# A change to a kernel

A Trainium2 kernel in Tile. Each change is traced through the code before it is run; then its result is given, and at the end why.

## The inputs

From the reference program:

~~~python
D_MODEL = 2048
BATCH = 1
SEQ = 128
DEPTH = 2
DEC_BATCH = 1
DEC_SEQ = 512
PAST_LEN = 256
GRID_W = 64
N_MIXERS = 2
N_ATTN_LAYERS = (DEPTH + 1) // 2
N_LRU_LAYERS = DEPTH // 2
HEAD_DIM = 128
N_HEADS = D_MODEL // HEAD_DIM
N_KV_HEADS = N_HEADS // 4
Q_PER_KV = N_HEADS // N_KV_HEADS
ATTN_WIDTH = N_HEADS * HEAD_DIM
KV_WIDTH = N_KV_HEADS * HEAD_DIM
AXIS_DIM = HEAD_DIM // 2
ROPE_THETA = 10000.0
Q_BLOCK = 128
LRU_WIDTH = D_MODEL
LRU_BLOCKS = 8
LRU_BLOCK_DIM = LRU_WIDTH // LRU_BLOCKS
CONV_WIDTH = 4
CONV_LEFT = (CONV_WIDTH - 1) // 2
CONV_RIGHT = CONV_WIDTH - 1 - CONV_LEFT
RG_C = 8.0
EPS = 1e-6
kernel_name = 'hybrid_dit_gqa_rglru_step'
F32 = jnp.float32
_drawn_inputs = setup_inputs
def setup_inputs(seed: int = 0) -> dict:
    key = jax.random.key(seed)
    ks = jax.random.split(key, 24)
    def nrm(k, shape, std):
        return std * jax.random.normal(k, shape, F32)
    a0 = jax.random.uniform(ks[22], (N_LRU_LAYERS, 2, LRU_WIDTH), F32, minval=0.9, maxval=0.999)
    s = a0 ** (1.0 / RG_C)
    lru_lambda = jnp.log(s) - jnp.log1p(-s)
    in_w = ATTN_WIDTH + 2 * KV_WIDTH + ATTN_WIDTH
    return {
        'x_prompt': nrm(ks[0], (BATCH, SEQ, D_MODEL), 1.0),
        'x_sample': nrm(ks[1], (DEC_BATCH, DEC_SEQ, D_MODEL), 1.0),
        'c': nrm(ks[2], (DEC_BATCH, D_MODEL), 1.0),
        'cache_k': nrm(ks[3], (DEC_BATCH, N_ATTN_LAYERS, PAST_LEN, N_KV_HEADS, HEAD_DIM), 1.0),
        'cache_v': nrm(ks[4], (DEC_BATCH, N_ATTN_LAYERS, PAST_LEN, N_KV_HEADS, HEAD_DIM), 1.0),
        'state_lru': nrm(ks[5], (DEC_BATCH, N_LRU_LAYERS, 2, LRU_WIDTH), 0.5),
        'c_ctx': nrm(ks[6], (D_MODEL,), 1.0),
        'w_mod': nrm(ks[7], (DEPTH, D_MODEL, 3 * D_MODEL), 0.5 * D_MODEL ** -0.5),
        'b_mod': nrm(ks[8], (DEPTH, 3 * D_MODEL), 0.01),
        'g_pre': 1.0 + nrm(ks[9], (DEPTH, D_MODEL), 0.05),
        'g_post': 1.0 + nrm(ks[10], (DEPTH, D_MODEL), 0.05),
        'w_in_attn': nrm(ks[11], (N_ATTN_LAYERS, D_MODEL, in_w), D_MODEL ** -0.5),
        'q_norm': 1.0 + nrm(ks[12], (N_ATTN_LAYERS, HEAD_DIM), 0.05),
        'k_norm': 1.0 + nrm(ks[13], (N_ATTN_LAYERS, HEAD_DIM), 0.05),
        'w_out_attn': nrm(ks[14], (N_ATTN_LAYERS, ATTN_WIDTH, D_MODEL), ATTN_WIDTH ** -0.5),
        'w_in_lru': nrm(ks[15], (N_LRU_LAYERS, D_MODEL, 2 * LRU_WIDTH), D_MODEL ** -0.5),
        'conv_w': nrm(ks[16], (N_LRU_LAYERS, CONV_WIDTH, LRU_WIDTH), CONV_WIDTH ** -0.5),
        'conv_b': nrm(ks[17], (N_LRU_LAYERS, LRU_WIDTH), 0.01),
        'w_rg_a': nrm(ks[18], (N_LRU_LAYERS, 2, LRU_BLOCKS, LRU_BLOCK_DIM, LRU_BLOCK_DIM), LRU_BLOCK_DIM ** -0.5),
        'b_rg_a': nrm(ks[19], (N_LRU_LAYERS, 2, LRU_WIDTH), 0.01),
        'w_rg_x': nrm(ks[20], (N_LRU_LAYERS, 2, LRU_BLOCKS, LRU_BLOCK_DIM, LRU_BLOCK_DIM), LRU_BLOCK_DIM ** -0.5),
        'b_rg_x': nrm(ks[21], (N_LRU_LAYERS, 2, LRU_WIDTH), 0.01),
        'lru_lambda': lru_lambda,
        'w_out_lru': nrm(ks[23], (N_LRU_LAYERS, LRU_WIDTH, D_MODEL), LRU_WIDTH ** -0.5),
    }
def setup_inputs(seed=0):
    import zlib
    import numpy as np
    out = dict(_drawn_inputs(seed))
    spreads = {}
    factors = {'g_post': 2.7, 'q_norm': 8.0, 'b_rg_a': 38.689, 'b_rg_x': 8.0}
    for name, (base, spread) in spreads.items():
        noise = np.random.default_rng([zlib.crc32(name.encode()), seed]).standard_normal(out[name].shape)
        drawn = base * np.exp(spread * noise) if base else spread * noise
        out[name] = __import__('jax').numpy.asarray(drawn.astype(out[name].dtype))
    for name, factor in factors.items():
        out[name] = (out[name] * factor).astype(out[name].dtype)
    return out
~~~

## The kernel

This version passes the check below.

~~~python
import math
from contextlib import ExitStack
import concourse.bass as bass
import concourse.tile as tile
from concourse import mybir
from concourse.masks import make_identity
from concourse._compat import with_exitstack
F32 = mybir.dt.float32
F32R = mybir.dt.float32r
BF16 = mybir.dt.bfloat16
AF = mybir.ActivationFunctionType
ALU = mybir.AluOpType
AX = mybir.AxisListType
PSUM = bass.MemoryType.PSUM
D = 2048
KT = 16
NL = 512
NP = 128
TW = 644
TH = TW // 2
PO = 514
TE = PO + NP
TOFF = [0, 128, 256, 384, PO]
PAIRS = [(0, 1), (2, 3), (4,)]
NH = 16
NKV = 4
HD = 128
EPS = 1e-6
QSCALE = HD ** -0.5
NORM = "dadad"
AHEAD = 3
QV = (1, 2, 3)
QO = (2, 2, 3)
PB = 4
GATE2 = (1, 2, 5)
GATE1 = (3, 4, 5, 6)
NB1 = 2
LAST = [[(0, 1)], [(2, 3), (4,)]]
@with_exitstack
def hybrid_step(ctx: ExitStack, tc: tile.TileContext, i, o):
    nc = tc.nc
    V, S, G, PE, SY = nc.vector, nc.scalar, nc.gpsimd, nc.tensor, nc.sync
    mult, add, sub = ALU.mult, ALU.add, ALU.subtract
    def pool(name, bufs, space=None, stack=None):
        kw = {} if space is None else {"space": space}
        return (stack or ctx).enter_context(
            tc.tile_pool(name=name, bufs=bufs, reuse_waits="tile", **kw))
    cst = pool("cst", 1)
    actp = pool("actp", 1)
    rawp = pool("rawp", 4)
    ring = pool("ring", 3)
    small = pool("small", 2)
    pss = ExitStack()
    ps = pool("psA", 2, PSUM, stack=pss)
    psG = pool("psG", 1, PSUM, stack=pss)
    g_s = [tc.dram_tile([128, TW], F32, name=f"g_s{h}") for h in range(NH)]
    q_s = tc.dram_tile([NL + NP, D], F32, name="q_s")
    k_s = tc.dram_tile([NL + NP, 512], F32, name="k_s")
    v_s = tc.dram_tile([NL + NP, 512], F32, name="v_s")
    x1_s = [tc.dram_tile([128, D], F32, name=f"x1_s{m}") for m in range(5)]
    y_s = [tc.dram_tile([128, TW], F32, name=f"y_s{k}") for k in range(KT)]
    def ps1():
        return ps.tile([128, 512], F32, name="p1", tag="p1")
    def psd():
        return ps.tile([128, 2, 512], F32, name="pd", tag="pd")
    hi = actp.tile([128, KT, TW], F32R, name="hi")
    lo = actp.tile([128, KT, TW], F32R, name="lo")
    for t in (hi, lo):
        for a, b in ((NL, PO), (TE, TW)):
            G.memset(t[:, :, a:b].bitcast(F32), 0.0)
    ident = cst.tile([128, 128], F32, name="ident")
    make_identity(nc, ident)
    ones = cst.tile([128, 128], F32R, name="ones")
    V.memset(ones.bitcast(F32), 1.0)
    sel = cst.tile([128, 2, 2], F32R, name="sel")
    V.memset(sel.bitcast(F32), 0.0)
    for c in range(2):
        V.memset(sel[:, c, c:c + 1].bitcast(F32), 1.0)
    sel4 = cst.tile([128, 2], F32, name="sel4")
    V.tensor_reduce(sel4, ident.rearrange("p (j q) -> p q j", q=32)[:, :2], axis=AX.X, op=add)
    def load_cols(name, parts, n_cols=128):
        rows = cst.tile([128, 128], F32, name="vr", tag="vr", bufs=2)
        r = 0
        for ap in parts:
            n = ap.shape[0]
            SY.dma_start(rows[r:r + n], ap)
            r += n
        p = ps1()
        PE.transpose(p[:, :r], rows[:r], ident[:r, :r])
        t = cst.tile([128, n_cols], F32, name=name)
        V.tensor_copy(t[:, :r], p[:, :r])
        return t
    def fold(ap):
        return ap.rearrange("(a f) -> a f", f=128)
    def fold2(ap):
        return ap.rearrange("l (a f) -> (l a) f", f=128)
    VD = load_cols("VD", [fold(i["c"][0]), fold(i["c_ctx"])], 32)
    cT = cst.tile([128, KT, 2], F32, name="cT")
    sg = small.tile([128, 32], F32, name="sg", tag="sg")
    S.activation(sg, VD, AF.Sigmoid)
    V.tensor_tensor(cT.rearrange("p k c -> p c k"), VD.rearrange("p (c k) -> p c k", c=2),
                    sg.rearrange("p (c k) -> p c k", c=2), op=mult)
    ce = cst.tile([128, 32], F32, name="ce")
    ct = cst.tile([128, 32], F32, name="ct")
    def lam_setup():
        lam = VC[:, 64:96]
        n = small.tile([128, 32], F32, name="ln", tag="l0")
        e = small.tile([128, 32], F32, name="le", tag="l1")
        w = small.tile([128, 32], F32, name="lw", tag="l2")
        p = small.tile([128, 32], F32, name="lp", tag="l3")
        V.tensor_scalar(n, lam, -1.0, None, op0=mult)
        V.tensor_tensor(n, n, lam, op=ALU.max)
        S.activation(e, n, AF.Exp, scale=-1.0)
        V.tensor_scalar(w, e, 2.0, None, op0=add)
        V.reciprocal(w, w)
        V.tensor_tensor(w, w, e, op=mult)
        V.tensor_tensor(e, w, w, op=mult)
        V.tensor_scalar(p, e, 1.0 / 19, 1.0 / 17, op0=mult, op1=add)
        for j in (15, 13, 11, 9, 7, 5, 3, 1):
            V.tensor_tensor(p, p, e, op=mult)
            V.tensor_scalar(p, p, 1.0 / j, None, op0=add)
        V.tensor_tensor(p, p, w, op=mult)
        V.tensor_scalar(n, lam, 0.0, None, op0=ALU.min)
        V.scalar_tensor_tensor(n, p, -2.0, n, op0=mult, op1=add)
        V.tensor_scalar(ce, n, 8.0, None, op0=mult)
        V.tensor_scalar(ct, n, -4.0, None, op0=mult)
    def rstd_of(ss, n, count, tag):
        v = small.tile([128, n], F32, name="rv", tag=tag + "v")
        r = small.tile([128, n], F32, name="rr", tag=tag + "r")
        a = small.tile([128, n], F32, name="ra", tag=tag + "a")
        V.tensor_scalar(v, ss, 1.0 / count, EPS, op0=mult, op1=add)
        S.activation(a, v, AF.Sqrt)
        V.reciprocal(r, a)
        V.tensor_tensor(a, v, r, op=mult)
        V.tensor_tensor(a, a, r, op=mult)
        V.tensor_scalar(a, a, -0.5, 1.5, op0=mult, op1=add)
        V.tensor_tensor(r, r, a, op=mult)
        return r
    shift = [cst.tile([128, KT, 2], F32, name=f"shift{l}") for l in range(2)]
    scale = [cst.tile([128, KT, 2], F32, name=f"scale{l}") for l in range(2)]
    def load_w(w, row0, nk, col0, n):
        raw = rawp.tile([128, 2048], F32, name="raw", tag="raw")
        rows = w[row0:row0 + nk * 128, col0:col0 + n].rearrange("(k p) n -> p k n", p=128)
        SY.dma_start(raw[:, :nk * n].rearrange("p (k n) -> p k n", k=nk), rows)
        return raw
    def split_w(src):
        n = src.shape[1]
        wh = ring.tile([128, 1024], F32R, name="wh", tag="wh")[:, :n]
        wl = ring.tile([128, 1024], F32R, name="wl", tag="wl")[:, :n]
        with tc.high_priority():
            S.copy(wh, src)
            V.tensor_tensor(wl, src, wh.bitcast(F32), op=sub)
        return wh, wl
    def mm3(out, ah, al, bh, bl, first, last):
        PE.matmul(out, ah, bh, start=first, stop=False)
        PE.matmul(out, ah, bl, start=False, stop=False)
        PE.matmul(out, al, bh, start=False, stop=last)
    def gemm_nat(w, col0, after=None, pairs=PAIRS):
        acc = [psd() for _ in pairs]
        for kb in range(4):
            raw = load_w(w, kb * 512, 4, col0, 512)
            for half in range(2):
                wh, wl = split_w(raw[:, half * 1024:half * 1024 + 1024])
                for (a, ms), k2 in [(x, y) for x in zip(acc, pairs) for y in range(2)]:
                    k = kb * 4 + half * 2 + k2
                    bh, bl = wh[:, k2 * 512:k2 * 512 + 512], wl[:, k2 * 512:k2 * 512 + 512]
                    for j, m in enumerate(ms):
                        mm3(a[:, j], hi[:, k, TOFF[m]:TOFF[m] + 128], lo[:, k, TOFF[m]:TOFF[m] + 128],
                            bh, bl, k == 0, k == KT - 1)
            if after:
                after()
        return acc
    def gemm_T_cols(outs, w, col0, t, after, first):
        for kb in range(2):
            raw = load_w(w, kb * 1024, 8, col0, 256)
            for half in range(2):
                wh, wl = split_w(raw[:, half * 1024:half * 1024 + 1024])
                for f in range(2):
                    for k4 in range(4):
                        k = kb * 8 + half * 4 + k4
                        c = slice(k4 * 256 + f * 128, k4 * 256 + f * 128 + 128)
                        PE.matmul(outs[f], wh[:, c], hi[:, k, t], start=(k == 0 and first[f]), stop=False,
                                  skip_group_check=True)
                        PE.matmul(outs[f], wh[:, c], lo[:, k, t], start=False, stop=False, skip_group_check=True)
                        PE.matmul(outs[f], wl[:, c], hi[:, k, t], start=False, stop=(k == KT - 1),
                                  skip_group_check=True)
            after()
    def gemm_T_part(acc, raw, k0):
        for half in range(2):
            wh, wl = split_w(raw[:, half * 1024:half * 1024 + 1024])
            for f in range(2):
                a = acc[f]
                for k4 in range(4):
                    k = k0 + half * 4 + k4
                    c = slice(k4 * 256 + f * 128, k4 * 256 + f * 128 + 128)
                    for h in range(2):
                        t = slice(h * TH, h * TH + TH)
                        mm3(a[:, h, :TH], wh[:, c], wl[:, c], hi[:, k, t], lo[:, k, t], k == 0, k == KT - 1)
    def gemm_T(w, col0, after=None):
        acc = [psd(), psd()]
        for kb in range(2):
            gemm_T_part(acc, load_w(w, kb * 1024, 8, col0, 256), kb * 8)
            if after:
                after()
        return acc
    w_in = i["w_in_attn"][0]
    xs = ExitStack()
    pa = pool("pa", 1, stack=xs)
    def x_rows(m):
        return i["x_sample"][0, m * 128:m * 128 + 128] if m < 4 else i["x_prompt"][0]
    xn = [pa.tile([128, D], F32, name=f"xn{m}") for m in range(5)]
    c32 = pa.tile([128, KT, 32], F32, name="c32")
    G.memset(c32, 0.0)
    G.tensor_copy(c32[:, :, :2], cT)
    vacc = [psG.tile([128, len(ms), 512], F32, name=f"pg{j}", tag=f"pg{j}") for j, ms in enumerate(PAIRS)]
    def load_x(m):
        ssx = small.tile([128, 1], F32, name="ssx", tag="ssx")
        junk = pa.tile([128, D], BF16, name="junk", tag="junk")
        S.activation(junk, xn[m], AF.Square, accum_out=ssx)
        rx = rstd_of(ssx, 1, D, "rx")
        V.tensor_scalar(xn[m], xn[m], rx, None, op0=mult)
    def gemv0(fb, kb, pm):
        raw = rawp.tile([128, 2048], F32, name="raw", tag="raw")
        r4 = raw.rearrange("p (k a n) -> p k a n", k=4, a=2)
        for a in range(2):
            SY.dma_start(r4[:, :, a], i["w_mod"][0, kb * 512:kb * 512 + 512,
                                                 a * D + fb * 256:a * D + fb * 256 + 256]
                         .rearrange("(k p) n -> p k n", p=128))
        for j in range(4):
            PE.matmul(pm[32 * j:32 * j + 32], c32[:, kb * 4 + j], raw[:, j * 512:j * 512 + 512],
                      start=(kb == 0), stop=(kb == 3))
    def row0(pm):
        row = pa.tile([128, 512], F32, name="row", tag="row", bufs=1)
        S.copy(row, pm)
        return row
    def cols0(fb, pm, row):
        pc = pm[:, :8]
        for b in range(4):
            PE.matmul(pc[:, 2 * b:2 * b + 2], row[:, b * 128:b * 128 + 128], sel4, start=True, stop=True)
        kt = fb * 2
        tmp = small.tile([128, 2, 2, 2], F32, name="mt", tag="mt")
        bm = VA[:, 32:64].rearrange("p (a k) -> p a k", a=2)[:, :, kt:kt + 2]
        V.tensor_tensor(tmp, pc.rearrange("p (a f c) -> p a f c", a=2, f=2),
                        bm.unsqueeze(3).to_broadcast([128, 2, 2, 2]), op=add)
        V.scalar_tensor_tensor(scale[0][:, kt:kt + 2], tmp[:, 1], 1.0,
                               VA[:, kt:kt + 2].unsqueeze(2).to_broadcast([128, 2, 2]), op0=add, op1=mult)
        V.tensor_copy(shift[0][:, kt:kt + 2], tmp[:, 0])
    def put(k, c, src, t):
        sc, sh = scale[0][:, k, c:c + 1], shift[0][:, k, c:c + 1]
        n = t.stop - t.start
        v = pa.tile([128, NL], F32, name="v", tag="v", bufs=2)
        S.activation(hi[:, k, t], src, AF.Identity, scale=sc, bias=sh)
        S.activation(v[:, :n], src, AF.Identity, scale=sc, bias=sh)
        V.tensor_tensor(lo[:, k, t], v[:, :n], hi[:, k, t].bitcast(F32), op=sub)
    def x_t(k):
        p = ps1()
        for m in range(4):
            PE.transpose(p[:, m * 128:m * 128 + 128], xn[m][:, k * 128:k * 128 + 128], ident)
        return p
    def load_wv(fb):
        w = pa.tile([128, 1024], F32, name="wv", tag="wv", bufs=2)
        SY.dma_start(w.rearrange("p (k n) -> p k n", k=2),
                     w_in[fb * 256:fb * 256 + 256, 2560:3072].rearrange("(k p) n -> p k n", p=128))
        return w
    def v_part(fb, k2, toks, w):
        k = fb * 2 + k2
        for m in toks:
            t = slice(TOFF[m], TOFF[m] + 128)
            b = slice(k2 * 512, k2 * 512 + 512)
            mm3(vacc[m // 2][:, m % 2], hi[:, k, t], lo[:, k, t], w[0][:, b], w[1][:, b], k == 0, k == KT - 1)
    VA = load_cols("VA", [fold2(i["g_pre"]), fold2(i["b_mod"])])
    with tc.manual_schedule():
        for m in range(5):
            SY.dma_start(xn[m], x_rows(m))
        for m in range(5):
            load_x(m)
        wv = None
        for n in range(9):
            now = n < 8
            if now:
                pm = ps.tile([128, 512], F32, name="pm", tag="pm", bufs=1)
                gemv0(n, 0, pm)
                wn = load_wv(n)
            if n:
                v_part(n - 1, 0, (0, 1), wv)
            if now:
                gemv0(n, 1, pm)
            if n:
                v_part(n - 1, 0, (2, 3), wv)
            if now:
                gemv0(n, 2, pm)
            if n:
                v_part(n - 1, 0, (4,), wv)
            if now:
                xt = [x_t(n * 2 + f) for f in range(2)]
                wn = split_w(wn)
                gemv0(n, 3, pm)
                row = row0(pm)
            if n:
                v_part(n - 1, 1, (0, 1), wv)
            if now:
                cols0(n, pm, row)
            if n:
                v_part(n - 1, 1, (2, 3, 4), wv)
            if now:
                for f in range(2):
                    put(n * 2 + f, 0, xt[f], slice(0, NL))
                p = ps1()
                for f in range(2):
                    PE.transpose(p[:, f * 128:f * 128 + 128], xn[4][:, (n * 2 + f) * 128:(n * 2 + f) * 128 + 128],
                                 ident)
                for f in range(2):
                    put(n * 2 + f, 1, p[:, f * 128:f * 128 + 128], slice(PO, TE))
                wv = wn
    VB = load_cols("VB", [fold2(i["conv_w"][0]), fold(i["conv_b"][0])], 80)
    VC = load_cols("VC", [fold2(i["b_rg_a"][0]), fold2(i["b_rg_x"][0]), fold2(i["lru_lambda"][0]),
                          fold2(i["state_lru"][0, 0])])
    xs.close()
    xs = ExitStack()
    pb = pool("pb", 1, stack=xs)
    def gemv():
        for part in range(2):
            for half in range(2):
                acc = [pb.tile([128, 1024], F32, name=f"ga{c}", tag=f"ga{c}") for c in range(2)]
                for kb in range(8):
                    w = rawp.tile([128, 2048], F32, name="raw", tag="raw")
                    w2 = w.rearrange("p (k n) -> p k n", k=2)
                    SY.dma_start(w2, i["w_mod"][1, kb * 256:kb * 256 + 256,
                                                part * D + half * 1024:part * D + half * 1024 + 1024]
                                 .rearrange("(k p) n -> p k n", p=128))
                    for k2 in range(2):
                        k = kb * 2 + k2
                        for c in range(2):
                            if k == 0:
                                V.tensor_scalar(acc[c], w2[:, k2], cT[:, k, c:c + 1], None, op0=mult)
                            else:
                                V.scalar_tensor_tensor(acc[c], w2[:, k2], cT[:, k, c:c + 1], acc[c],
                                                       op0=mult, op1=add)
                    yield
                pd_ = psd()
                for c in range(2):
                    ah, al = split_w(acc[c])
                    for j, x in enumerate((ah, al)):
                        for b in range(2):
                            PE.matmul(pd_[:2, b], sel[:, c], x[:, b * 512:b * 512 + 512], start=(c + j == 0),
                                      stop=(c + j == 2))
                row = pb.tile([2, 2, 512], F32, name="row", tag="row")
                S.copy(row, pd_[:2])
                for k in range(8):
                    PE.transpose(pd_[:, 0, 2 * k:2 * k + 2], row[:, k // 4, (k % 4) * 128:(k % 4) * 128 + 128],
                                 ident[:2, :2])
                kt = half * 8
                src = pd_[:, 0, :16].rearrange("p (k c) -> p c k", c=2)
                bcol = VA[:, 80 + part * 16 + kt:80 + part * 16 + kt + 8].unsqueeze(1).to_broadcast([128, 2, 8])
                if part == 0:
                    V.tensor_tensor(shift[1][:, kt:kt + 8].rearrange("p k c -> p c k"), src, bcol, op=add)
                else:
                    tmp = small.tile([128, 2, 8], F32, name="gt", tag="gt")
                    V.tensor_tensor(tmp, src, bcol, op=add)
                    gp = VA[:, 16 + kt:16 + kt + 8].unsqueeze(1).to_broadcast([128, 2, 8])
                    V.scalar_tensor_tensor(scale[1][:, kt:kt + 8].rearrange("p k c -> p c k"), tmp, 1.0,
                                           gp, op0=add, op1=mult)
    gv = gemv()
    credit = [0.0]
    def background():
        credit[0] += 32 / 36
        while credit[0] >= 1:
            credit[0] -= 1
            next(gv, None)
    tab = {}
    for nm in ("rope_cos", "rope_sin"):
        t = pb.tile([128, 4, 128], F32, name=nm)
        SY.dma_start(t, i[nm].rearrange("(m p) d -> p m d", p=128))
        tab[nm] = t
    gains, ropeC, ropeS = {}, {}, {}
    for nm in ("q", "k"):
        g = pb.tile([128, 128], F32, name=f"gain_{nm}")
        src = i[nm + "_norm"]
        SY.dma_start(g, src[0:1, :].to_broadcast([128, 128]))
        if nm == "q":
            V.tensor_scalar(g, g, QSCALE, None, op0=mult)
        gains[nm] = g
        C = pb.tile([128, 4, 128], F32, name=f"ropeC_{nm}")
        V.tensor_tensor(C, tab["rope_cos"], g.unsqueeze(1).to_broadcast([128, 4, 128]), op=mult)
        Sn = pb.tile([128, 4, 2, 2, 32], F32, name=f"ropeS_{nm}")
        s5 = tab["rope_sin"].rearrange("p m (a h e) -> p m a h e", a=2, h=2)
        g4 = g.rearrange("p (a h e) -> p a h e", a=2, h=2)
        for m in range(4):
            for h in range(2):
                V.tensor_tensor(Sn[:, m, :, h], s5[:, m, :, h], g4[:, :, 1 - h], op=mult)
        ropeC[nm], ropeS[nm] = C, Sn
    def norm_rope(acc, nm, dst, extra=None):
        for a, ms in zip(acc, PAIRS):
            n = len(ms)
            qf = pb.tile([128, 2, 512], F32, name="qf", tag="qf", bufs=2)
            qs = pb.tile([128, 2, 512], F32, name="qs", tag="qs", bufs=2)
            S.copy(qf[:, :n], a[:, :n])
            S.activation(qs[:, :n], a[:, :n], AF.Square)
            ss = small.tile([128, 8], F32, name="ss", tag="ss")
            nh = n * 4
            V.tensor_reduce(ss[:, :nh], qs[:, :n].rearrange("p m (h d) -> p (m h) d", d=128), axis=AX.X, op=add)
            r = rstd_of(ss[:, :nh], nh, HD, f"rq{n}")
            qv = qf[:, :n].rearrange("p m (h d) -> p (m h) d", d=128)
            V.tensor_tensor(qv, qv, r.unsqueeze(2).to_broadcast([128, nh, 128]), op=mult)
            if ms[0] < 4:
                t2 = pb.tile([128, 2, 512], F32, name="t2", tag="t2")
                for j, m in enumerate(ms):
                    q3 = qf[:, j].rearrange("p (h d) -> p h d", d=128)
                    V.tensor_tensor(qs[:, j].rearrange("p (h d) -> p h d", d=128), q3,
                                    ropeC[nm][:, m].unsqueeze(1).to_broadcast([128, 4, 128]), op=mult)
                    q5 = qf[:, j].rearrange("p (h a f e) -> p h a f e", h=4, a=2, f=2)
                    t5 = t2[:, j].rearrange("p (h a f e) -> p h a f e", h=4, a=2, f=2)
                    for f in range(2):
                        V.tensor_tensor(t5[:, :, :, f], q5[:, :, :, 1 - f],
                                        ropeS[nm][:, m, :, f].unsqueeze(1).to_broadcast([128, 4, 2, 32]), op=mult)
                V.tensor_tensor(qs, qs, t2, op=add)
            else:
                V.tensor_tensor(qs[:, 0].rearrange("p (h d) -> p h d", d=128),
                                qf[:, 0].rearrange("p (h d) -> p h d", d=128),
                                gains[nm].unsqueeze(1).to_broadcast([128, 4, 128]), op=mult)
                if extra is not None:
                    G.dma_start(extra, qs[:, 0])
            G.dma_start(dst[ms[0] * 128:ms[0] * 128 + n * 128].rearrange("(m p) n -> p m n", p=128), qs[:, :n])
    def g_evac(acc, gb):
        for f in range(2):
            th = pb.tile([128, 2, 512], F32, name="qs", tag="qs", bufs=2)
            gg = pb.tile([128, 2, 512], F32, name="qf", tag="qf", bufs=2)
            S.activation(th[:, :, :TH], acc[f][:, :, :TH], AF.Tanh, scale=0.5)
            V.scalar_tensor_tensor(gg[:, :, :TH], th[:, :, :TH], 1.0, acc[f][:, :, :TH], op0=add, op1=mult)
            G.dma_start(g_s[gb * 2 + f].rearrange("p (h t) -> p h t", h=2), gg[:, :, :TH])
    for a, ms in zip(vacc, PAIRS):
        n = len(ms)
        vf = pb.tile([128, 2, 512], F32, name="qf", tag="qf", bufs=2)
        (V.tensor_copy if ms[0] == 2 else S.copy)(vf[:, :n], a[:, :n])
        G.dma_start(v_s[ms[0] * 128:ms[0] * 128 + n * 128].rearrange("(m p) n -> p m n", p=128), vf[:, :n])
        if ms[0] == 4:
            G.dma_start(o["new_cache_v"], vf[:, 0])
    pss.close()
    ps = pool("ps", 4, PSUM, stack=pss)
    norm_rope(gemm_nat(w_in, 2048, background), "k", k_s, o["new_cache_k"])
    for n in range(4):
        norm_rope(gemm_nat(w_in, n * 512, background), "q", q_s[:, n * 512:n * 512 + 512])
    for gb in range(8):
        g_evac(gemm_T(w_in, 3072 + gb * 256, background), gb)
    for _ in gv:
        pass
    lam_setup()
    xs.close()
    pss.close()
    xs = ExitStack()
    pc_ = pool("pc", 1, stack=xs)
    psS = pool("psS", 2, PSUM, stack=xs)
    psH = pool("psH", 4, PSUM, stack=xs)
    def pst():
        return psS.tile([128, 2, 512], F32, name="sp", tag="sp")
    def psh():
        return psH.tile([128, 512], F32, name="ph", tag="ph")
    def attn_kv(j):
        c = slice(j * 128, j * 128 + 128)
        raw = rawp.tile([128, 2048], F32, name="raw", tag="raw")
        kx = raw[:, :896].rearrange("p (t d) -> p t d", d=128)
        vx = pc_.tile([128, 7, 128], F32, name="vx", tag="vx")
        for x, cache, scr in ((kx, "cache_k", k_s), (vx, "cache_v", v_s)):
            SY.dma_start(x[:, 0:2], i[cache][0, 0, :, j, :].rearrange("(t p) d -> p t d", p=128))
            SY.dma_start(x[:, 2:7], scr[:, c].rearrange("(t p) d -> p t d", p=128))
        kh = pc_.tile([128, 896], F32R, name="kh", tag="kh", bufs=2)
        kl = pc_.tile([128, 896], F32R, name="kl", tag="kl", bufs=2)
        for a, e in ((0, 4), (4, 7)):
            p = psh()
            n = (e - a) * 128
            for t in range(a, e):
                PE.transpose(p[:, (t - a) * 128:(t - a) * 128 + 128], kx[:, t], ident)
            d = slice(a * 128, e * 128)
            S.copy(kh[:, d], p[:, :n])
            V.tensor_tensor(kl[:, d], p[:, :n], kh[:, d].bitcast(F32), op=sub)
        return kh, kl, vx
    def attn_v(j):
        kh, kl, vx = kvs[j]
        vh = pc_.tile([128, 7, 128], F32R, name="vh", tag="vh")
        vl = pc_.tile([128, 7, 128], F32R, name="vl", tag="vl")
        S.copy(vh, vx)
        G.tensor_tensor(vl, vx, vh.bitcast(F32), op=sub)
        vs[j] = (vh, vl)
    def attn_q(h):
        raw = rawp.tile([128, 2048], F32, name="raw", tag="raw")
        qx = raw[:, :640].rearrange("p (t d) -> p t d", t=5)
        SY.dma_start(qx, q_s[:, h * 128:h * 128 + 128].rearrange("(t p) d -> p t d", p=128))
        gt = raw[:, 640:640 + TW]
        SY.dma_start(gt, g_s[h])
        qh = ring.tile([128, 1024], F32R, name="wh", tag="wh")
        ql = ring.tile([128, 1024], F32R, name="wl", tag="wl")
        qs_[h] = qh, ql, gt, raw[:, 640 + TW:640 + TW + 512], qx
    def attn_qt(h, a, e):
        qh, ql, _, _, qx = qs_[h]
        p = psh()
        for m in range(a, e):
            PE.transpose(p[:, (m - a) * 128:(m - a) * 128 + 128], qx[:, m], ident)
        d = slice(a * 128, e * 128)
        n = (e - a) * 128
        S.copy(qh[:, d], p[:, :n])
        V.tensor_tensor(ql[:, d], p[:, :n], qh[:, d].bitcast(F32), op=sub)
    def softmax(sv, n, P, eng):
        mx = small.tile([128, 2], F32, name="mx", tag="mx", bufs=4)
        sm = small.tile([128, 2], F32, name="sm", tag="sm", bufs=4)
        rs = small.tile([128, 2], F32, name="rs", tag="rs", bufs=4)
        V.tensor_reduce(mx[:, :n], sv, axis=AX.XY if n == 1 else AX.X, op=ALU.max, negate=True)
        for j in range(n):
            src, dst = (sv, P) if n == 1 else (sv[:, j], P[:, j])
            S.activation(dst, src, AF.Exp, bias=mx[:, j:j + 1], accum_out=sm[:, j:j + 1])
        V.reciprocal(rs[:, :n], sm[:, :n])
        for j in range(n):
            dst = P if n == 1 else P[:, j]
            if eng == "a":
                S.activation(dst, dst, AF.Copy, scale=rs[:, j:j + 1])
            elif eng == "p":
                G.tensor_scalar(dst, dst, rs[:, j:j + 1], None, op0=mult)
            else:
                V.tensor_scalar(dst, dst, rs[:, j:j + 1], None, op0=mult)
    kvs, vs, qs_, live = {}, {}, {}, {}
    def stage_s(it):
        h, m = it
        j = h // 4
        kh, kl = kvs[j][:2]
        qh, ql = qs_[h][:2]
        sp = pst()
        P = pc_.tile([128, 2, 384], F32, name="P", tag="P", bufs=PB)
        live[it] = P
        if m < 4:
            t = slice(m * 128, m * 128 + 128)
            for b in range(2):
                ks = slice(b * 384, b * 384 + 384)
                mm3(sp[:, b, :384], qh[:, t], ql[:, t], kh[:, ks], kl[:, ks], True, True)
            softmax(sp[:, :, :384], 1, P, NORM[m])
        else:
            for e in range(2):
                qh, ql = qs_[h - 1 + e][:2]
                mm3(sp[:, e, :128], qh[:, 512:640], ql[:, 512:640], kh[:, 768:896], kl[:, 768:896], True, True)
            softmax(sp[:, :, :128], 2, P[:, :, :128], NORM[4])
    pts = {}
    def stage_t(it):
        h, m = it
        P = live.pop(it)
        if m in (0, 2, 4):
            pts["h"] = pc_.tile([128, 6, 256], F32R, name="pth", tag="pth", bufs=2)
            pts["l"] = pc_.tile([128, 6, 256], F32R, name="ptl", tag="ptl", bufs=2)
        pth, ptl = pts["h"], pts["l"]
        if m < 4:
            qc = slice((m % 2) * 128, (m % 2) * 128 + 128)
            for b in range(2):
                pt = psh()
                for c in range(3):
                    PE.transpose(pt[:, c * 128:c * 128 + 128], P[:, b, c * 128:c * 128 + 128], ident)
                src = pt[:, :384].rearrange("p (c q) -> p c q", q=128)
                dh, dl = pth[:, b * 3:b * 3 + 3, qc], ptl[:, b * 3:b * 3 + 3, qc]
                S.copy(dh, src)
                V.tensor_tensor(dl, src, dh.bitcast(F32), op=sub)
        else:
            pt = psh()
            for e in range(2):
                PE.transpose(pt[:, e * 128:e * 128 + 128], P[:, e, :128], ident)
            S.copy(pth[:, 0], pt[:, :256])
            V.tensor_tensor(ptl[:, 0], pt[:, :256], pth[:, 0].bitcast(F32), op=sub)
        return pth, ptl
    pos = {}
    def stage_v(it, pth, ptl):
        h, m = it
        vh, vl = vs[h // 4]
        if m in (0, 2):
            return
        if m in (1, 4):
            pos[h] = psh()
        po = pos[h]
        if m < 4:
            c = (m // 2) * 256
            for kt in range(6):
                mm3(po[:, c:c + 256], vh[:, kt], vl[:, kt], pth[:, kt], ptl[:, kt], kt == 0, kt == 5)
        else:
            mm3(po[:, :256], vh[:, 6], vl[:, 6], pth[:, 0], ptl[:, 0], True, True)
        if m < 3:
            return
        yv = qs_[h][3]
        if m == 3:
            V.scalar_tensor_tensor(yv, po, 0.5, qs_[h][2][:, :512], op0=mult, op1=mult)
            S.copy(hi[:, h, :512], yv)
            G.tensor_tensor(lo[:, h, :512], yv, hi[:, h, :512].bitcast(F32), op=sub)
        else:
            h0 = h - 1
            for e in range(2):
                V.scalar_tensor_tensor(yv[:, e * 128:e * 128 + 128], po[:, e * 128:e * 128 + 128], 0.5,
                                       qs_[h0 + e][2][:, PO:TE], op0=mult, op1=mult)
            y2 = yv[:, :256].rearrange("p (h t) -> p h t", h=2)
            S.copy(hi[:, h0:h0 + 2, PO:TE], y2)
            V.tensor_tensor(lo[:, h0:h0 + 2, PO:TE], y2, hi[:, h0:h0 + 2, PO:TE].bitcast(F32), op=sub)
    items = []
    for h in range(NH):
        items += [(h, m) for m in range(4)]
        if h % 2:
            items.append((h, 4))
    done = {}
    kvs[0] = attn_kv(0)
    attn_q(0)
    attn_qt(0, 0, 4)
    attn_qt(0, 4, 5)
    def step_s(n):
        if n < len(items):
            stage_s(items[n])
    def step_t(n):
        if 0 <= n - AHEAD < len(items):
            done[n - AHEAD] = stage_t(items[n - AHEAD])
    def step_v(n):
        a = n - AHEAD - 1
        if 0 <= a < len(items):
            h, m = items[a]
            if m == 0 and h % 4 == 0:
                attn_v(h // 4)
            stage_v((h, m), *done.pop(a))
    def step_q(n):
        if n >= len(items):
            return
        h, m = items[n]
        nxt = h + 1
        if nxt < NH:
            if m == 3 and h % 4 == 3:
                kvs[nxt // 4] = attn_kv(nxt // 4)
            q0, q1, q2 = QO if h % 2 else QV
            if m == q0:
                attn_q(nxt)
            if m == q1:
                attn_qt(nxt, 0, 4)
            if m == q2:
                attn_qt(nxt, 4, 5)
    for n in range(len(items) + AHEAD + 1):
        for f in (step_s, step_t, step_v, step_q):
            f(n)
    xs.close()
    ps = pool("ps2", 4, PSUM)
    gpool = pool("gpool", 1)
    def gate_cols(l, ps_, Gs):
        for n in range(4):
            c0 = 2 * D + n * 512
            acc = gpool.tile([128, 2, 512], F32, name="ga", tag="ga")
            gp = gpool.tile([128, 512], F32, name="gp", tag="gp")
            SY.dma_start(gp, i["g_post"][l:l + 1, n * 512:n * 512 + 512].to_broadcast([128, 512]))
            G.memset(acc, 0.0)
            for c in range(2):
                SY.dma_start(acc[0:1, c], i["b_mod"][l:l + 1, c0:c0 + 512])
            for kb in range(4):
                raw = load_w(i["w_mod"][l], kb * 512, 4, c0, 512)
                for k4 in range(4):
                    for c in range(2):
                        V.scalar_tensor_tensor(acc[:, c], raw[:, k4 * 512:k4 * 512 + 512],
                                               cT[:, kb * 4 + k4, c:c + 1], acc[:, c], op0=mult, op1=add)
                yield
            Gc = ps_[0].tile([128, 2, 512], F32, name="Gc", tag="Gc", bufs=2)
            pg = psd()
            ah, al = split_w(acc.rearrange("p c n -> p (c n)"))
            for c in range(2):
                PE.matmul(pg[:, c], ones, ah[:, c * 512:c * 512 + 512], start=True, stop=False)
                PE.matmul(pg[:, c], ones, al[:, c * 512:c * 512 + 512], start=False, stop=True)
            V.tensor_tensor(Gc, pg, gp.unsqueeze(1).to_broadcast([128, 2, 512]), op=mult)
            Gs.append(Gc)
    def drain(g):
        for _ in g:
            pass
    def out_proj(w, p, gc, Gs, finish, late=None, double=()):
        oG = p.tile([128, 5, D], F32, name="oG")
        ss = p.tile([128, 5, 4], F32, name="sso")
        rest = iter(())
        kb = [0]
        def after():
            kb[0] += 1
            for _ in range(2 if kb[0] in double else 1):
                next(gc, None)
            next(rest, None)
            if late:
                late(kb[0])
        for n in range(4):
            cs = slice(n * 512, n * 512 + 512)
            for grp in ([PAIRS] if n < 3 else LAST):
                acc = gemm_nat(w, n * 512, after, pairs=grp)
                drain(rest)
                Gc = Gs[n]
                for a, ms in zip(acc, grp):
                    k, c = len(ms), ms[0] // 4
                    V.tensor_tensor(oG[:, ms[0]:ms[0] + k, cs], a[:, :k],
                                    Gc[:, c].unsqueeze(1).to_broadcast([128, k, 512]), op=mult)
                    for j, m in enumerate(ms):
                        S.activation(a[:, j], a[:, j], AF.Square, accum_out=ss[:, m, n:n + 1])
                if n == 3:
                    rest = finish(grp, oG, ss)
        return rest
    def post_rstd(ms, ss):
        k = len(ms)
        st = small.tile([128, 2], F32, name="sst", tag="sst")
        V.tensor_reduce(st[:, :k], ss[:, ms[0]:ms[0] + k], axis=AX.X, op=add)
        return rstd_of(st[:, :k], k, D, f"ro{k}")
    def x1_tile(m, oG, r, j, src):
        raw = rawp.tile([128, 2048], F32, name="raw", tag="raw")
        SY.dma_start(raw, src)
        V.scalar_tensor_tensor(raw, oG[:, m], r[:, j:j + 1], raw, op0=mult, op1=add)
        return raw
    xs = ExitStack()
    pd = pool("pd", 1, stack=xs)
    def finish0(grp, oG, ss):
        rs = [post_rstd(ms, ss) for ms in grp]
        for ms, r in zip(grp, rs):
            for j, m in enumerate(ms):
                xt = x1_tile(m, oG, r, j, x_rows(m))
                G.dma_start(x1_s[m], xt)
                sx = small.tile([128, 1], F32, name="sx", tag="sx")
                S.activation(oG[:, m], xt, AF.Square, accum_out=sx)
                r1 = rstd_of(sx, 1, D, "r1")
                V.tensor_scalar(oG[:, m], xt, r1, None, op0=mult)
                if m:
                    yield
        for ms in grp:
            n, c, t0 = len(ms), ms[0] // 4, TOFF[ms[0]]
            nk = 8 // n
            t = slice(t0, t0 + n * 128)
            for kb in range(KT // nk):
                p = psd()
                pv = p.rearrange("p b n -> p (b n)").rearrange("p (k j t) -> p k j t", k=nk, j=n)
                for k in range(nk):
                    kk = kb * nk + k
                    for j, m in enumerate(ms):
                        PE.transpose(pv[:, k, j], oG[:, m, kk * 128:kk * 128 + 128], ident)
                v = pd.tile([128, 8, 128], F32, name="v", tag="v", bufs=2)
                vv = v.rearrange("p (k j) t -> p k j t", k=nk)
                for k in range(nk):
                    kk = kb * nk + k
                    sc, sh = scale[1][:, kk, c:c + 1], shift[1][:, kk, c:c + 1]
                    if k * n * 2 >= 8:
                        S.activation(vv[:, k], pv[:, k], AF.Identity, scale=sc, bias=sh)
                    else:
                        V.tensor_scalar(vv[:, k], pv[:, k], sc, sh, op0=mult, op1=add)
                ks = slice(kb * nk, kb * nk + nk)
                v3 = v.rearrange("p (k j) t -> p k (j t)", k=nk)
                S.copy(hi[:, ks, t], v3)
                V.tensor_tensor(lo[:, ks, t], v3, hi[:, ks, t].bitcast(F32), op=sub)
                if kb % 2:
                    yield
    gates = [], []
    gc0 = gate_cols(0, [pd], gates[0])
    rest = out_proj(i["w_out_attn"][0], pd, gc0, gates[0], finish0, double=GATE2)
    w_l = i["w_in_lru"][0]
    p0s = []
    for blk in range(NB1):
        p0 = psd()
        p0s.append(p0)
        for e in range(2):
            gemm_T_cols([p0[:, e, 0:256], p0[:, e, 256:512]], w_l, e * D + blk * 256, slice(0, 256),
                        lambda: next(rest, None), (True, False))
    drain(rest)
    xs.close()
    xs = ExitStack()
    pe = pool("pe", 1, stack=xs)
    st = cst.tile([128, 2, KT], F32, name="st")
    def pad():
        xp = pe.tile([128, TW + 4], F32, name="xp", tag="xp")
        G.memset(xp[:, 0:1], 0.0)
        G.memset(xp[:, TW + 1:], 0.0)
        return xp
    def conv(xp, kt):
        xc = pe.tile([128, TW], F32, name="xc", tag="xc", bufs=3)
        V.tensor_scalar(xc, xp[:, 0:TW], VB[:, kt:kt + 1], VB[:, 64 + kt:65 + kt], op0=mult, op1=add)
        for j in range(1, 4):
            V.scalar_tensor_tensor(xc, xp[:, j:j + TW], VB[:, j * 16 + kt:j * 16 + kt + 1], xc,
                                   op0=mult, op1=add)
        xh = pe.tile([128, TW], F32R, name="xh", tag="xh", bufs=2)
        xl = pe.tile([128, TW], F32R, name="xl", tag="xl", bufs=2)
        S.copy(xh, xc)
        V.tensor_tensor(xl, xc, xh.bitcast(F32), op=sub)
        return xc, xh, xl
    pfs = []
    gc1 = gate_cols(1, pfs, gates[1])
    for blk in range(8):
        if blk in GATE1:
            next(gc1)
        xcs, gbs = [], []
        if blk < NB1:
            p0 = p0s[blk]
            t2 = slice(256, TW)
            n2 = TW - 256
            px, pg = psd(), psd()
            gemm_T_cols([px[:, 0, :n2], px[:, 1, :n2]], w_l, blk * 256, t2, lambda: None, (True, True))
            for f in range(2):
                xp = pad()
                S.copy(xp[:, 1:257], p0[:, 0, f * 256:f * 256 + 256])
                S.copy(xp[:, 257:TW + 1], px[:, f, :n2])
                xcs.append(conv(xp, blk * 2 + f))
            gemm_T_cols([pg[:, 0, :n2], pg[:, 1, :n2]], w_l, D + blk * 256, t2, lambda: None, (True, True))
            for f in range(2):
                g = pe.tile([128, TW], F32, name="gb", tag="gb", bufs=3)
                for dst, src in ((g[:, :256], p0[:, 1, f * 256:f * 256 + 256]), (g[:, 256:], pg[:, f, :n2])):
                    S.activation(dst, src, AF.Tanh, scale=0.5)
                    V.scalar_tensor_tensor(dst, dst, 1.0, src, op0=add, op1=mult)
                gbs.append(g)
        else:
            acc = gemm_T(w_l, blk * 256)
            for f in range(2):
                xp = pad()
                S.copy(xp[:, 1:TW + 1].rearrange("p (h t) -> p h t", h=2), acc[f][:, :, :TH])
                xcs.append(conv(xp, blk * 2 + f))
            acc = gemm_T(w_l, D + blk * 256)
            for f in range(2):
                g = pe.tile([128, TW], F32, name="gb", tag="gb", bufs=3)
                g2 = g.rearrange("p (h t) -> p h t", h=2)
                S.activation(g2, acc[f][:, :, :TH], AF.Tanh, scale=0.5)
                V.scalar_tensor_tensor(g2, g2, 1.0, acc[f][:, :, :TH], op0=add, op1=mult)
                gbs.append(g)
        raw = rawp.tile([128, 2048], F32, name="raw", tag="raw")
        r4 = raw.rearrange("p (g d k n) -> p g d k n", g=2, d=2, k=2)
        for g, nm in enumerate(("w_rg_a", "w_rg_x")):
            for d in range(2):
                SY.dma_start(r4[:, g, d], i[nm][0, d, blk].rearrange("(k p) n -> p k n", p=128))
        wg = [split_w(raw[:, g * 1024:g * 1024 + 1024]) for g in range(2)]
        for f in range(2):
            ft = blk * 2 + f
            gt = [pe.tile([128, 2, TW], F32, name=n_, tag=n_, bufs=b_)
                  for n_, b_ in (("R", 2), ("I", 2))]
            for d in range(2):
                for g in range(2):
                    a = psd()
                    wh, wl = wg[g]
                    for k in range(2):
                        c0 = (d * 2 + k) * 256 + f * 128
                        for h in range(2):
                            t = slice(h * TH, h * TH + TH)
                            mm3(a[:, h, :TH], wh[:, c0:c0 + 128], wl[:, c0:c0 + 128],
                                xcs[k][1][:, t], xcs[k][2][:, t], k == 0, k == 1)
                    bc = 32 * g + d * 16 + ft
                    S.activation(gt[g][:, d].rearrange("p (h t) -> p h t", h=2), a[:, :, :TH], AF.Sigmoid,
                                 bias=VC[:, bc:bc + 1])
            R, I = gt
            T = pe.tile([128, 2, TW], F32, name="T", tag="T", bufs=1)
            for d in range(2):
                S.activation(T[:, d], R[:, d], AF.Tanh, scale=ct[:, d * 16 + ft:d * 16 + ft + 1])
            for d in range(2):
                S.activation(R[:, d], R[:, d], AF.Exp, scale=ce[:, d * 16 + ft:d * 16 + ft + 1])
            V.scalar_tensor_tensor(T, R, 1.0, T, op0=add, op1=mult)
            V.tensor_scalar(R, T, -1.0, 1.0, op0=mult, op1=add)
            G.memset(R[:, :, NL:PO], 0.0)
            V.scalar_tensor_tensor(T, T, -2.0, T, op0=add, op1=mult)
            S.activation(T, T, AF.Sqrt, scale=-1.0)
            V.tensor_tensor(I, I, xcs[f][0].unsqueeze(1).to_broadcast([128, 2, TW]), op=mult)
            V.tensor_tensor(I, I, T, op=mult)
            G.memset(I[:, :, NL:PO], 0.0)
            G.tensor_copy(I[:, 1, NL:NL + 1], VC[:, 96 + 16 + ft:97 + 16 + ft])
            V.tensor_tensor_scan(T[:, 0, :TE], R[:, 0, :TE], I[:, 0, :TE], VC[:, 96 + ft:97 + ft], op0=mult, op1=add)
            V.tensor_tensor_scan(T[:, 1, :TE][:, ::-1], R[:, 1, :TE][:, ::-1], I[:, 1, :TE][:, ::-1], 0.0,
                                 op0=mult, op1=add)
            G.tensor_copy(st[:, 0, ft:ft + 1], T[:, 0, TE - 1:TE])
            G.tensor_copy(st[:, 1, ft:ft + 1], T[:, 1, PO:PO + 1])
            V.tensor_tensor(R[:, 0, :TE], T[:, 0, :TE], T[:, 1, :TE], op=add)
            V.scalar_tensor_tensor(R[:, 0, :TE], R[:, 0, :TE], 0.5, gbs[f][:, :TE], op0=mult, op1=mult)
            G.dma_start(y_s[ft][:, :TE], R[:, 0, :TE])
    xs.close()
    def final_state():
        p = psd()
        PE.transpose(p[:32, 0, :128], st.rearrange("p d k -> p (d k)"), ident)
        row = small.tile([32, 128], F32, name="grow", tag="grow")
        S.copy(row, p[:32, 0, :128])
        G.dma_start(o["new_state_lru"], row)
    def load_y(k):
        raw = rawp.tile([128, 2048], F32, name="raw", tag="raw")
        for e in range(2):
            r = raw[:, e * TE:e * TE + TE]
            SY.dma_start(r, y_s[k + e][:, :TE])
            S.copy(hi[:, k + e, :TE], r)
            V.tensor_tensor(lo[:, k + e, :TE], r, hi[:, k + e, :TE].bitcast(F32), op=sub)
    for k in range(0, KT - 2, 2):
        load_y(k)
    pf = pool("pf", 1)
    pfs.append(pf)
    def finish1(grp, oG, ss):
        rs = [post_rstd(ms, ss) for ms in grp]
        for ms, r in zip(grp, rs):
            for j, m in enumerate(ms):
                raw = rawp.tile([128, 2048], F32, name="raw", tag="raw")
                SY.dma_start(raw, x1_s[m])
                dst = o["y_sample"][m * 128:m * 128 + 128] if m < 4 else o["y_prompt"]
                nh = 2 if m >= 2 else 1
                for h in range(nh):
                    c = slice(h * D // nh, (h + 1) * D // nh)
                    V.scalar_tensor_tensor(raw[:, c], oG[:, m, c], r[:, j:j + 1], raw[:, c], op0=mult, op1=add)
                    (SY if m >= 2 else G).dma_start(dst[:, c], raw[:, c])
        yield
    def late(kb):
        if kb == 2:
            load_y(KT - 2)
        if kb == 4:
            final_state()
    drain(out_proj(i["w_out_lru"][0], pf, gc1, gates[1], finish1, late))
_INS = ["x_prompt", "x_sample", "c", "cache_k", "cache_v", "state_lru", "c_ctx", "w_mod", "b_mod", "g_pre",
        "g_post", "w_in_attn", "q_norm", "k_norm", "w_out_attn", "w_in_lru", "conv_w", "conv_b", "w_rg_a",
        "b_rg_a", "w_rg_x", "b_rg_x", "lru_lambda", "w_out_lru"]
_OUTS = {"y_prompt": (NP, D), "y_sample": (NL, D), "new_cache_k": (NP, 512), "new_cache_v": (NP, 512),
         "new_state_lru": (32, 128)}
def _rope_tables():
    import numpy as np
    n = np.arange(NL)
    inv = (np.float32(10000.0) ** (-np.arange(0, 64, 2, dtype=np.float32) / np.float32(64))).astype(np.float32)
    ar = (n // 64).astype(np.float32)[:, None] * inv
    ac = (n % 64).astype(np.float32)[:, None] * inv
    ang = np.concatenate([ar, ar, ac, ac], axis=-1).astype(np.float32)
    sin = np.sin(ang)
    sin[:, 0:32] *= -1
    sin[:, 64:96] *= -1
    return np.cos(ang).astype(np.float32), sin.astype(np.float32)
def kernel(**inputs):
    import numpy as np
    import concourse.bacc as bacc
    from concourse.bass_utils import run_bass_kernel_spmd
    nc = bacc.Bacc("TRN2", target_bir_lowering=False, num_devices=1)
    arrays = {n: np.ascontiguousarray(inputs[n]) for n in _INS}
    arrays["rope_cos"], arrays["rope_sin"] = _rope_tables()
    ins = {n: nc.dram_tensor(n, a.shape, mybir.dt.from_np(a.dtype), kind="ExternalInput").ap()
           for n, a in arrays.items()}
    outs = {n: nc.dram_tensor(n, s, F32, kind="ExternalOutput").ap() for n, s in _OUTS.items()}
    with tile.TileContext(nc) as tc:
        hybrid_step(tc, ins, outs)
    r = run_bass_kernel_spmd(nc, [arrays], core_ids=[0]).results[0]
    return (r["y_prompt"].reshape(1, NP, D), r["y_sample"].reshape(1, NL, D),
            r["new_cache_k"].reshape(1, 1, NP, NKV, HD), r["new_cache_v"].reshape(1, 1, NP, NKV, HD),
            r["new_state_lru"].reshape(1, 1, 2, D))
~~~

## The check

Each version is built for the chip and then run in the instruction-level simulator with its race detector on. The run must end, and the outputs must be finite and agree with the reference within bounds. A version can fail by a data race, a semaphore race, a deadlock, NaN or inf, wrong values, a read of memory that it has not written, or a refusal by the build. The simulator fills memory that was never written with NaN and refuses most reads of bytes that still belong to an earlier tile. Tile gives a tile its slot at its first write; tiles of one tag take their slots in the order in which the code first writes them, while other ready work may be reordered; a deadlock over slots is found when the kernel is built.

## Change 1, to the kernel above

~~~diff
--- before.py
+++ after.py
@@ -363,7 +363,7 @@
     gv = gemv()
     credit = [0.0]
     def background():
-        credit[0] += 32 / 36
+        credit[0] += 32 / 33
         while credit[0] >= 1:
             credit[0] -= 1
             next(gv, None)
@@ -423,11 +423,10 @@
             G.dma_start(dst[ms[0] * 128:ms[0] * 128 + n * 128].rearrange("(m p) n -> p m n", p=128), qs[:, :n])
     def g_evac(acc, gb):
         for f in range(2):
-            th = pb.tile([128, 2, 512], F32, name="qs", tag="qs", bufs=2)
-            gg = pb.tile([128, 2, 512], F32, name="qf", tag="qf", bufs=2)
-            S.activation(th[:, :, :TH], acc[f][:, :, :TH], AF.Tanh, scale=0.5)
-            V.scalar_tensor_tensor(gg[:, :, :TH], th[:, :, :TH], 1.0, acc[f][:, :, :TH], op0=add, op1=mult)
-            G.dma_start(g_s[gb * 2 + f].rearrange("p (h t) -> p h t", h=2), gg[:, :, :TH])
+            gg = rawp.tile([128, 2048], F32, name="raw", tag="raw")[:, :TW].rearrange("p (h t) -> p h t", h=2)
+            S.activation(gg, acc[f][:, :, :TH], AF.Tanh, scale=0.5)
+            V.scalar_tensor_tensor(gg, gg, 1.0, acc[f][:, :, :TH], op0=add, op1=mult)
+            G.dma_start(g_s[gb * 2 + f].rearrange("p (h t) -> p h t", h=2), gg)
     for a, ms in zip(vacc, PAIRS):
         n = len(ms)
         vf = pb.tile([128, 2, 512], F32, name="qf", tag="qf", bufs=2)
@@ -459,7 +458,7 @@
         c = slice(j * 128, j * 128 + 128)
         raw = rawp.tile([128, 2048], F32, name="raw", tag="raw")
         kx = raw[:, :896].rearrange("p (t d) -> p t d", d=128)
-        vx = pc_.tile([128, 7, 128], F32, name="vx", tag="vx")
+        vx = raw[:, 896:1792].rearrange("p (t d) -> p t d", d=128)
         for x, cache, scr in ((kx, "cache_k", k_s), (vx, "cache_v", v_s)):
             SY.dma_start(x[:, 0:2], i[cache][0, 0, :, j, :].rearrange("(t p) d -> p t d", p=128))
             SY.dma_start(x[:, 2:7], scr[:, c].rearrange("(t p) d -> p t d", p=128))
~~~

### Trace

**Step 1. The hunks.**
- Hunk 1: the `background` credit goes from 32/36 to 32/33 per call. It moves the trace points of `gemv` (tags `raw`, `wh`, `wl`, `ga0`, `ga1`, `row`, `gt`, PSUM tag `pd`).
- Hunk 2: `g_evac` drops the `qs` and `qf` tiles. `gg` becomes 644 fp32 columns of a `raw` tile (`rawp`, 4 slots), viewed [128, 2, 322] and updated in place.
- Hunk 3: `vx` leaves `pc_` and becomes columns 896:1792 of the `raw` tile that holds `kx`.

**Step 2. Hunk 1, counts.** `background` is called 5 × 4 = 20 times by `gemm_nat` and 8 × 2 = 16 times by `gemm_T`, 36 in all, matching the old divisor. `gemv` has 32 yields. Its `psd()` tails run on `next` number 9, 17, 25 and 33.

Cumulative credit is 32c/33, so tails fall at calls 10, 18, 26 and 35 (33.9). Before, they fell near calls 11, 20, 29 and in the final `for _ in gv`. Call 33 lands on 32 up to rounding, which shifts one step by a call at most. After exhaustion, `next(gv, None)` does nothing.

**Step 3. Hunk 1, PSUM slots.** Pool `ps` has 4 `pd` slots of 2 banks each. Does a tail find a slot?
- Calls 10 and 18 fall after kb=1 of a `gemm_nat`. Three accumulators are open and `pd_` is the fourth. The previous three are released by `norm_rope`, traced earlier.
- Call 26 is the last call of gb=2, and call 35 the first of gb=7. Two accumulators plus `pd_` make three.

Each tail's `pd_` is read within the tail, by `S.copy(row, ...)` and the `shift[1]` write or the add into `tmp`. No slot waits on later code, and `scale[1]` is first read in `finish0`.

**Step 4. Hunk 2, shapes and slots.** `TW` = 644, `TH` = 322, and 644 ≤ 2048. `gg` matches `acc[f][:, :, :TH]`. Tanh reads PSUM and writes SBUF. The `scalar_tensor_tensor` has one SBUF input, one PSUM input and an output identical to the SBUF input. The Trainium skill (PSUM — Partial Sum Buffer) allows a VectorE instruction one PSUM tensor input. The value is still (tanh(x/2)+1)·x.

All 644 columns are written before `G.dma_start` reads them. Each `gg` is last read by that DMA, traced before the next `raw` allocation. At most one `raw` tile is open in trace order here, so a slot always frees.

**Step 5. Hunk 3, shape.** 896:1792 is 7 × 128 columns, disjoint from `kx`, inside 2048. DMAs write `x[:, 0:2]` and `x[:, 2:7]`, covering all seven blocks before `attn_v` reads them. The open question is lifetime: the tile now stays live until `attn_v(j)`, not only until the K transposes.

**Step 6. Lifetimes of `raw` in attention.** Items per head pair: even h has m=0..3, odd h has m=0..4. Head h starts at n0(h) = 9·(h/2) for even h, and that value of h−1 plus 4 for odd h. So n0 = 0, 4, 9, 13, 18, 22, 27, 31, 36.

Allocations in `step_q`:
- even h calls `attn_q(h+1)` at m=1 (`QV`): q1 at n=1, q3 at 10, q5 at 19;
- odd h calls it at m=2 (`QO`): q2 at 6, q4 at 15, q6 at 24;
- `attn_kv` runs at m=3 when h%4=3: kv1 at n=16, kv2 at 34, kv3 at 52;
- kv0 and q0 come before the loop.

Last reads happen in `step_v`, with a = n − 4. Item (h,4) reads `qs_[h0 + e][2][:, PO:TE]` for both heads and uses `qs_[h][3]`. So q0 and q1 end at a=8, n=12. q2 and q3 end at a=17, n=21. q4 and q5 end at a=26, n=30. `attn_v(j)` runs at a = n0(4j): n=4 for j=0, n=22 for j=1.

**Step 7. Live count, group 0.**
- n=1: kv0, q0, q1 are live, three tiles.
- n=4: `attn_v(0)` ends kv0.
- n=6 adds q2 and n=10 adds q3: q0, q1, q2, q3 fill four slots.
- n=12 ends q0 and q1.

The first group fits.

**Step 8. Live count, group 1.**
- n=15: q4 joins q2 and q3, three.
- n=16: kv1 makes four.
- n=19: item (4,1) allocates q5. Holders are q2 and q3 (to n=21), q4 (to n=30) and kv1 (now to n=22). That is a fifth tile in trace order.

In the passing code kv1 ended at n=16 with its transposes, so q5 fitted. The excess is new, and it recurs at q9 (n=37) and q13 (n=55). Does the release needed by q5 depend on q5?

**Step 9. Following the wait.** The first write of q5 is a DMA and waits for a slot. The earliest releases come from `stage_v((3,4))` at n=21. That needs `po` from `psh()` at n=21 and `pth`, `ptl` from `stage_t` of a=17 at n=20.

Tag `ph` tiles in trace order:
- n=19: `stage_t(3,3)` takes two; `stage_v(3,2)` returns early.
- n=20: `stage_t(3,4)` takes one. `stage_v(3,3)` reuses `pos[3]`. Then `step_q` for item (4,2), with `q1` = 2, calls `attn_qt(5, 0, 4)`: `p = psh()`, first written by `PE.transpose(..., qx[:, m], ident)`, which reads q5.
- n=21: `stage_t(4,0)` takes two, then `stage_v(3,4)` runs `pos[h] = psh()` for m=4.

Tiles of one tag are first written in code order. So `po` of (3,4) comes after the `p` of `attn_qt(5,0,4)`, which needs the q5 load, which needs a `raw` slot. The releases of q2 and q3 need that `po`. This path is a cycle.

**Step 10. Other exits.** Can q4 or kv1 free a slot instead?
- q4 is held until n=30, behind further `ph` tiles. It cannot.
- kv1 is released once `attn_v(1)` has run `S.copy(vh, vx)` and `G.tensor_tensor(vl, vx, ...)`. `vh` and `vl` come from `pc_ = pool("pc", 1, ...)` with no `bufs`, so each has one slot. Group 0's `vh` is last read by `mm3(po[:, :256], vh[:, 6], vl[:, 6], ...)` in `stage_v((3,4))`, the first write of the same blocked `po`. So kv1 cannot be released by reordering either.

All four holders wait on a `ph` tile ordered after the transpose that needs q5.

**Step 11. Weighing.** Hunks 1 and 2 close: the slot counts are four or fewer, and all bytes are written before being read. Space does not grow, since `vx` leaves `pc_`. Hunk 3 makes five `raw` tiles needed at n=19 with four slots, and every release is tied to `po` of (3,4) through `ph` order and the single `vh` slot. The cycle holds on every schedule. A deadlock over slots is found at build, before any simulated read, so the forecast is deadlock.

Verdict before the run: it deadlocks (chance of passing: 6 in 100).

### Result

The version deadlocked.

~~~text
DeadlockException: Deadlock detected!
Tile raw_5848 (needed by I-5849, InstDMACopy from kernel.py::486) is waiting for a slot of tag 'raw' (without tag= or offset=, a tile's tag is its name) of pool 'rawp' (bufs=4); all of that tag's slots are held by raw_5290, raw_5460, raw_5658, raw_5720.
Tile vh_5971 (needed by I-5973, InstTensorCopy from kernel.py::480) is waiting for a slot of tag 'vh' (without tag= or offset=, a tile's tag is its name) of pool 'pc' (bufs=1); all of that tag's slots are held by vh_5211.
If the tiles on a line above must be live at the same time, raise bufs= for their tag or give some of them another tag.
  line 919, in kernel: with tile.TileContext(nc) as tc:
~~~

## Trying a fix

Steps 8 to 10 found it: `raw_5848` is q5, blocked by four holders of `raw`, and `vh_5971` is group 1's, blocked by `vh_5211`. `QV` requests q5 two items too early. Moving all even-head requests to m=3 preserves hunk 3 and also covers q9 and q13.

~~~diff
--- before.py
+++ after.py
@@ -30,5 +30,5 @@
 NORM = "dadad"
 AHEAD = 3
-QV = (1, 2, 3)
+QV = (3, 3, 3)
 QO = (2, 2, 3)
 PB = 4
~~~

At n=21, `step_v` now precedes the q5 request and releases q2 and q3, leaving q4, kv1 and q5. The `raw` peak is four at kv1 and kv2. The load and both transposes still precede `stage_s` of (5,0) at n=22, and `ring` needs at most three slots. No allocation grows. Hunks 1 and 2 remain the residual risk, since the deadlock kept them from being simulated. Chance of passing: 91 in 100.

The patched version passed the check.

The run confirms that waiting until m=3 frees a slot for q5, and nothing was run on a chip. The patch cures the fault and keeps all three hunks, none of them tested alone. It gives up early loading and transposing of the next head on every even head, though only heads 4, 8 and 12 needed the delay; a narrower mend is a condition in `step_q`. The peak of four also occurs at kv3.

## Why change 1 failed

The deciding rule, from the check's description, is that tiles of one tag are first written in code order; a slot frees only after its tile's last use. Before the change, `vx` had its own `pc_` tile, so the `raw` tile that holds `kx` ended with the K transposes and the early request found a slot.

On a chip. The build stops while the instructions are being ordered, so no program exists and nothing reaches a chip.

The trace in hindsight. Steps 8 to 10 decided it, and they hold: the fifth `raw` tile, the `ph` order and the single `vh` slot. The message confirms the two waits but does not name heads. Step 4's "At most one `raw` tile is open in trace order here" holds too: `gemv` yields only after the last use of its `w`, and each `load_w` tile closes before `background` runs. The patched version keeps hunks 1 to 3, which supports steps 2 to 5 for the simulator. It moves q3 from n=10 to n=12, so it does not test step 7's count at n=10.

To carry over. When a buffer is folded into a tile of a shared tag, move that tile's end to the buffer's last reader and recount live tiles at each later allocation against `bufs`. If the count exceeds it, follow each holder's release through single-slot tags and first-write order to see whether it depends on the waiting tile. If it does, check whether the request can move behind a release and still come before its first reader.
